# A change to a kernel

A Trainium2 kernel in Tile. Each change is traced through the code before it is run; then its result is given, and at the end why.

## The inputs

From the reference program:

~~~python
D_MODEL = 2048
BATCH = 1
SEQ = 256
DEPTH = 2
CTX_LEN = 256
GRID_W = 64
D_MIX = D_MODEL
D_CONV = D_MIX // 2
D_RET = D_MIX - D_CONV
RET_HEADS = 8
RET_HEAD_DIM = D_RET // RET_HEADS
CONV_WIDTH = 3
CHUNK = 128
D_IN = 4 * D_CONV + 4 * D_RET
ROPE_BASE = 10000.0
RET_DECAY_OFFSET = 5.0
EPS = 1e-6
DEPTH_2 = 1
HEAD_DIM = 128
MIX_WIDTH = D_MODEL
N_HEADS_TOTAL = MIX_WIDTH // HEAD_DIM
N_HEADS_SB = N_HEADS_TOTAL // 2
N_HEADS_DIL = N_HEADS_TOTAL - N_HEADS_SB
SB_WIDTH = N_HEADS_SB * HEAD_DIM
DIL_WIDTH = N_HEADS_DIL * HEAD_DIM
IN_WIDTH = 3 * (SB_WIDTH + DIL_WIDTH)
IN_SPLITS = (SB_WIDTH, 2 * SB_WIDTH, 3 * SB_WIDTH, 3 * SB_WIDTH + DIL_WIDTH, 3 * SB_WIDTH + 2 * DIL_WIDTH)
D_FF = -(-8 * D_MODEL // (3 * 256)) * 256
PLI_DIM = 256
BLOCK = 128
DIL_GROUPS = ((128, 1), (512, 4), (2048, 16))
NUM_BUCKETS = 32
MAX_DISTANCE = 2048
RMS_EPS = 1e-6
_first_inputs = second_inputs
_narrow_inputs = second_inputs
_drawn_inputs = setup_inputs
def setup_inputs(seed=0):
    out = dict(first_inputs(seed))
    for name, value in second_inputs(seed + 1).items():
        if name != "x":
            out[name + "_2"] = value
    return out
def setup_inputs(seed=0):
    import zlib
    import numpy as np
    out = dict(_drawn_inputs(seed))
    spreads = {}
    factors = {}
    for name, (base, spread) in spreads.items():
        noise = np.random.default_rng([zlib.crc32(name.encode()), seed]).standard_normal(out[name].shape)
        drawn = base * np.exp(spread * noise) if base else spread * noise
        out[name] = jnp.asarray(drawn.astype(out[name].dtype))
    for name, factor in factors.items():
        out[name] = (out[name] * factor).astype(out[name].dtype)
    return out
~~~

## The kernel

This version passes the check below. Parts that the changes do not touch are left out, as marked.

~~~python
import math
from contextlib import ExitStack
import numpy as np
import concourse.bass as bass
import concourse.tile as tile
from concourse import mybir
from concourse._compat import with_exitstack
F32 = mybir.dt.float32
F32R = mybir.dt.float32r
BF16 = mybir.dt.bfloat16
AF = mybir.ActivationFunctionType
ALU = mybir.AluOpType
AX = mybir.AxisListType
PSUM = bass.MemoryType.PSUM
DRAM = bass.MemoryType.DRAM
P = 128
D = 2048
KT = D // P
L = 256
DFF = 5632
FT = DFF // P
EPS = 1e-6
NEG = -1e30
PRI = 400
HOT = 1000
HS = 128.0 ** -0.5
PLACE = 224
STEP = 32
CA = {}
CR = {}
CB = {}
def _layout(d, spec):
    o = 0
    for n, w in spec:
        d[n] = (o, o + w)
        o += w
    return o
NCA = _layout(CA, [("ident", 128), ("ones", 128), ("pad", 2), ("nhalf", 8)])
NCR = _layout(CR, [("ropec", 256), ("ropes", 256), ("dabs", 128), ("dsg", 128), ("pos", 8)])
NCB = _layout(CB, [("negtri", 128), ("negones", 128), ("md", 128), ("cmul", 384),
                   ("onehot", 384), ("negm", 384)])
VEC_ROWS = [
# ... lines 43 to 78 left out
    mult = (d >= 0) * ((d <= 128) * 1.0 + (d % 4 == 0) + (d % 16 == 0))
# ... lines 80 to 92 left out
def blocks(w):
    r, n = w.shape
    return w.reshape(r // (2 * P), 2, P, n // 512, 512).transpose(3, 0, 2, 1, 4)
def mod_blocks(w):
    first = w[0, :, :2 * D].reshape(D, 2, 8, 256).transpose(0, 2, 1, 3).reshape(D, 2 * D)
    return np.concatenate([blocks(first), blocks(w[0, :, 2 * D:]), blocks(w[1])])
def features(a):
    t, f = a.shape
    return a.T.reshape(f // P, P, t).transpose(1, 0, 2)
# ... lines 102 to 117 left out
def arrange(v):
    return [
        ("x", features(v["x"][0])), ("ctx", features(v["ctx"][0])), ("vec", vectors(v)),
        ("w_mod", mod_blocks(v["w_mod"])), ("w_in", np.stack([blocks(w) for w in v["w_in"]])),
        ("ret_decay_f", v["ret_decay_f"]), ("ret_decay_b", v["ret_decay_b"]),
        ("w_out", np.stack([blocks(w) for w in v["w_out"]])), ("p", features(v["p_2"][0, 0])),
        ("w_in_2", blocks(v["w_in_2"][0])), ("w_out_2", blocks(v["w_out_2"][0])), ("rel_bias", v["rel_bias_2"]),
        ("w_gate_up", blocks(v["w_gate_up_2"][0])), ("w_down", blocks(v["w_down_2"][0])),
        ("w_pli_gate", blocks(v["w_pli_gate_2"][0])), ("w_pli_proj", blocks(v["w_pli_proj_2"][0]))]
@with_exitstack
def kernel_body(ctx: ExitStack, tc: tile.TileContext, x, cx, vec, w_mod, w_in, ret_decay_f, ret_decay_b,
# ... lines 129 to 133 left out
    def mk(pool, shape, tag, dt=F32, bufs=None):
        uid[0] += 1
        return pool.tile(shape, dt, tag=tag, name=f"{tag}_{uid[0]}", bufs=bufs)
    consts = ctx.enter_context(tc.tile_pool(name="consts", bufs=1))
    wraw = ctx.enter_context(tc.tile_pool(name="wraw", bufs=4))
    wsp = ctx.enter_context(tc.tile_pool(name="wsp", bufs=1))
    rp = ctx.enter_context(tc.tile_pool(name="rp", bufs=1))
    sm = ctx.enter_context(tc.tile_pool(name="sm", bufs=2))
    tb = ctx.enter_context(tc.tile_pool(name="tb", bufs=3))
    dram = ctx.enter_context(tc.tile_pool(name="dram", bufs=1, space=DRAM))
    ctx.enter_context(tc.manual_schedule(engines={mybir.EngineType.PE}))
    psm = ctx.enter_context(tc.tile_pool(name="psm", bufs=5, space=PSUM))
    pss = ctx.enter_context(tc.tile_pool(name="pss", bufs=3, space=PSUM))
    def main_ps():
        return mk(psm, [P, 512], "mm")
    def side_ps():
        return mk(pss, [P, 512], "sd")
    ca = mk(consts, [P, NCA], "ca")
    sqa = [mk(consts, [P, L], f"sqa{s}") for s in range(2)]
    vecs = mk(consts, [P, 3 * P], "vecs")
    nc.scalar.dma_start(out=vecs, in_=vec)
    nc.scalar.dma_start(out=ca, in_=kca)
    def C(name, rows=P):
        a, b = CA[name]
        return ca[:rows, a:b]
    ident, ones = C("ident"), C("ones")
    V = {}
    for g, rows in enumerate(VEC_ROWS):
        o = g * P
        for n, cnt in rows:
            V[n] = vecs[:, o:o + cnt]
            o += cnt
    def hot():
        return tc.high_priority(offset=HOT)
    def rsq(v, n, tag="rq"):
        r = mk(sm, [P, n], tag)
        with hot():
            nc.gpsimd.tensor_tensor(out=r, in0=v, in1=C("nhalf")[:, :n], op=ALU.pow)
        return r
    def mean_eps(ps, n, width):
        v = mk(sm, [P, n], "mv")
        with hot():
            nc.vector.tensor_scalar(out=v, in0=ps, scalar1=1.0 / width, scalar2=EPS, op0=ALU.mult, op1=ALU.add)
        return v
    def tok_sums(accs):
        ps = side_ps()
        for a, acc in enumerate(accs):
            for t in range(2):
                nc.tensor.matmul(ps[:, 2 * a + t:2 * a + t + 1], lhsT=acc[:, t * P:(t + 1) * P],
                                 rhs=ones[:, 0:1], start=True, stop=True)
        return ps[:, :2 * len(accs)]
    def bcast_rows(r, n, tag):
        ps = side_ps()
        for t in range(n):
            dg = mk(sm, [P, P], "dg")
            with hot():
                nc.vector.tensor_scalar(out=dg, in0=ident, scalar1=r[:, t:t + 1], scalar2=None, op0=ALU.mult)
            nc.tensor.matmul(ps[:, t * P:(t + 1) * P], lhsT=ones, rhs=dg, start=True, stop=True)
        o = mk(sm, [P, n * P], tag, bufs=1)
        with hot():
            nc.scalar.copy(out=o, in_=ps[:, :n * P])
        return o
    class Side:
        def __init__(self, act, rate, num=1, den=1, new=False):
            self.new = new
            self.gens, self.act, self.cap, self.rate, self.num, self.den, self.c = [], [], act, rate, num, den, 0
        def step(self):
# ... lines 201 to 204 left out
            for _ in range(self.rate):
                if len(self.act) < self.cap and self.gens:
                    self.act.insert(0 if self.new else len(self.act), self.gens.pop(0))
                if self.act and self.act[0] not in seen:
                    g = self.act.pop(0)
                    try:
                        next(g)
                        self.act.append(g)
                        seen.append(g)
                    except StopIteration:
                        pass
        def drain(self):
            n, self.num, self.den = (self.num, self.den), 1, 1
            while self.gens or self.act:
                self.step()
            self.num, self.den = n
    def pair(pool, n, tag):
        b = mk(pool, [P, 2, n], tag, F32R)
        return b[:, 0, :], b[:, 1, :], b
    pumps = []
    def pump():
        for q in pumps:
            q.step()
    pri = [0]
    turn = [0]
    WB = 3
# ... lines 231 to 238 left out
    def shifted(tag, at):
        b = mk(wsp, [P, 1024 + STEP // 4], tag, F32R)
        return b[:, at // 4:at // 4 + 1024].rearrange("p (a n) -> p a n", a=2)
    def split(raw, nk, width, at):
        ring[0] = (ring[0] + 1) % WB
        hi, lo = (shifted(f"{part}{ring[0]}", at)[:, :nk, :width] for part in ("whi", "wlo"))
        with tc.high_priority(offset=pri[0]):
            nc.scalar.copy(out=hi, in_=raw)
            nc.vector.tensor_tensor(out=lo, in0=raw, in1=hi, op=ALU.subtract)
        return hi, lo
    class Block:
        def __init__(self, w, cols, mov, T, mode, nk, dst=None):
            self.w, self.cols, self.mov, self.T, self.mode, self.nk = w, cols, mov, T, mode, nk
            self.done = 0
            self.dst = dst or self.room
            self.nt = [wd // P if mode == "fm" else T // P for _, wd in cols]
            self.wide = mode == "fm" and T == L
            self.ps = None
        def room(self, n):
            turn[0] = (turn[0] + 1) % KT
            return mk(rp, [P, L], f"b{turn[0]}")
        def load(self, kk, col):
            c0, wd = col
            raw = mk(wraw, [P, 2, 512], "raw")[:, :len(kk), :wd]
            nc.sync.dma_start(out=raw, in_=self.w[c0 // 512, kk[0] // 2][:, :, c0 % 512:c0 % 512 + wd])
            return split(raw, len(kk), wd, 0 if self.wide else STEP)
        def steps(self, kk, ahead=False):
            if self.ps is None:
                self.ps = [[main_ps() for _ in range(n)] for n in self.nt]
            T, d0 = self.T, self.done
            self.done += len(kk)
            whl = [self.load(kk, col) for col in self.cols] if ahead else None
            if ahead:
                yield
            for ci, col in enumerate(self.cols):
                hi, lo = whl[ci] if ahead else self.load(kk, col)
                for n in range(self.nt[ci]):
                    ps = self.ps[ci][n]
                    s = slice(n * P, (n + 1) * P)
                    for a, k in enumerate(kk):
                        xh, xl, xb = self.mov(k)
                        if self.wide:
                            tri = [(hi[:, a, s], xb[:, :, :T]), (lo[:, a, s], xh[:, :T])]
                            o = [ps, ps[:, :T]]
                        elif self.mode == "fm":
                            tri = [(hi[:, a, s], xh[:, :T]), (hi[:, a, s], xl[:, :T]), (lo[:, a, s], xh[:, :T])]
                            o = [ps[:, :T]] * 3
                        else:
                            tri = [(xh[:, s], hi[:, a, :]), (xh[:, s], lo[:, a, :]), (xl[:, s], hi[:, a, :])]
                            o = [ps[:, :col[1]]] * 3
                        for b, (l_, r_) in enumerate(tri):
                            nc.tensor.matmul(o[b], lhsT=l_, rhs=r_, start=d0 + a == 0 and b == 0,
                                             stop=d0 + a == self.nk - 1 and b == len(tri) - 1)
                    if self.wide and self.done == self.nk:
                        f = self.dst(n)
                        with hot():
                            nc.scalar.copy(out=f, in_=ps[:, T:])
                            nc.vector.tensor_tensor(out=f, in0=ps[:, :T], in1=f, op=ALU.add)
                        self.ps[ci][n] = f
                    yield
                if not ahead:
                    pump()
        def unit(self, kk):
            for _ in self.steps(kk):
                pass
        def run(self, korder):
            for a in range(0, len(korder), 2):
                self.unit(korder[a:a + 2])
            return self.ps
    p1 = ExitStack()
    ap_ = p1.enter_context(tc.tile_pool(name="ap", bufs=1, side="right", reuse_waits="tile"))
    big = p1.enter_context(tc.tile_pool(name="big", bufs=1))
    mk(big, [P, 72], "pad")
    t1 = p1.enter_context(tc.tile_pool(name="t1", bufs=1))
    st0 = ExitStack()
    wst = st0.enter_context(tc.tile_pool(name="wst", bufs=3))
    at = None
    cr = mk(t1, [P, NCR], "cr")
    def R_(name):
        a, b = CR[name]
        return cr[:, a:b]
    xr = [None] * KT
    cr_ = [None] * KT
    rb = [None, None]
    xin = []
    for s, src in enumerate((x, cx)):
        for a in range(2):
            tag = ("qT", "kT", "v", "big1")[2 * s + a]
            xi = mk(big if tag == "big1" else t1, [P, 8, L], tag)
            xin.append(xi)
            for b in (0, 4):
                tc.keep_in_program_order(nc.sync.dma_start(out=xi[:, b:b + 4, :],
                                                           in_=src[:, 8 * a + b:8 * a + b + 4, :]))
            for b in range(8):
                (xr, cr_)[s][8 * a + b] = xi[:, b, :]
    s2 = smalls["s2"][:, :2 * KT].rearrange("p (k v) -> p k v", v=2)
    nc.scalar.activation(out=s2[:, :, 0], in_=V["c"], func=AF.Silu)
    nc.scalar.activation(out=s2[:, :, 1], in_=V["cctx"], func=AF.Silu)
    s2w = mk(t1, [P, 4 * KT], "s2w")
    nc.vector.tensor_copy(out=s2w[:, :2 * KT], in_=smalls["s2"][:, :2 * KT])
    nc.vector.memset(s2w[:, 2 * KT:], 0.0)
    def squares(s):
        for g in range(4):
            sq = mk(ap_, [P, 1024], f"a{14 + g % 2}")
            nc.scalar.activation(out=sq, in_=xin[2 * s + g // 2][:, 4 * (g % 2):4 * (g % 2) + 4, :]
                                 .rearrange("p k t -> p (k t)"), func=AF.Square)
            acc = mk(tb, [P, L], "tmp") if g else sqa[s]
            nc.vector.tensor_reduce(out=acc, in_=sq.rearrange("p (k t) -> p t k", k=4), axis=AX.X, op=ALU.add)
            if g:
                nc.vector.tensor_tensor(out=sqa[s], in0=sqa[s], in1=acc, op=ALU.add)
    modc = [[smalls[f"mod{l}{v}"] for v in range(2)] for l in range(2)]
    def mod_bg(todo):
        for l, cols, nv in todo:
            for cb in cols:
                acc = [mk(t1, [P, 512], f"macc{v}") for v in range(nv)]
                for kc in range(0, KT, 2):
                    raw = mk(wraw, [P, 2, 512], "raw")
                    nc.sync.dma_start(out=raw, in_=w_mod[12 * l + cb, kc // 2])
                    for a in range(2):
                        for v in range(nv):
                            sc = s2[:, kc + a, v:v + 1]
                            if kc + a == 0:
                                nc.vector.tensor_scalar(out=acc[v], in0=raw[:, a, :], scalar1=sc,
                                                        scalar2=None, op0=ALU.mult)
                            else:
                                nc.vector.scalar_tensor_tensor(out=acc[v], in0=raw[:, a, :], scalar=sc,
                                                               in1=acc[v], op0=ALU.mult, op1=ALU.add)
                    yield
                for v in range(nv):
                    ps = side_ps()
                    for n in range(4):
                        nc.tensor.transpose(ps[:, n * P:(n + 1) * P], acc[v][:, n * P:(n + 1) * P], ident)
                    col = mk(sm, [P, 4], "mcol")
                    nc.vector.tensor_reduce(out=col, in_=ps.rearrange("p (n t) -> p n t", n=4), axis=AX.X, op=ALU.add)
                    mod_add(l, v, cb * 4, 4, col)
    def mod_add(l, v, t0, n, ps):
        nc.vector.scalar_tensor_tensor(out=modc[l][v][:, t0:t0 + n], in0=ps,
                                       scalar=1.0 if KT <= t0 < 2 * KT else 0.0,
                                       in1=V[f"bm{l}"][:, t0:t0 + n], op0=ALU.add, op1=ALU.add)
    rows = {}
    def mod0_cols(j, weave):
        pr = side_ps()
        for g in range(4):
            raws = []
            for a in range(2):
                raws.append(mk(wst if a else wraw, [P, 2, 512], "raw"))
                nc.sync.dma_start(out=raws[a], in_=w_mod[j, 2 * g + a])
            for q in range(4):
                k = 4 * g + q
                nc.tensor.matmul(pr[32 * q:32 * q + 32, :], lhsT=s2w[:, 2 * k:2 * k + 32], rhs=raws[q // 2][:, q % 2, :],
                                 start=g == 0, stop=g == 3, tile_position=(0, 32 * q))
            if g == 3:
                row = mk(t1, [P, 512], "macc0")
                nc.scalar.copy(out=row, in_=pr)
                rows[j] = row
            weave(j, g)
    def mod0_turn(j):
        ps = side_ps()
        for n in range(4):
            nc.tensor.transpose(ps[:, n * P:(n + 1) * P], rows[j][:, n * P:(n + 1) * P], ident)
        col = mk(sm, [P, 4, 2], "mcol")
        nc.vector.tensor_reduce(out=col, in_=ps.rearrange("p (n q r) -> p n r q", n=4, q=4)[:, :, 0:2, :], axis=AX.X,
                                op=ALU.add)
        for v in range(2):
            for a in range(2):
                mod_add(0, v, a * KT + 2 * j, 2, col[:, 2 * a:2 * a + 2, v])
            m = modc[0][v][:, KT + 2 * j:KT + 2 * j + 2]
            nc.vector.tensor_tensor(out=m, in0=m, in1=V["nw0"][:, 2 * j:2 * j + 2], op=ALU.mult)
    A = [None] * KT
    def put_split(dst, col, src):
        hi, lo = (d[:, col:col + src.shape[-1]] for d in dst[:2])
        nc.scalar.copy(out=hi, in_=src)
        nc.vector.tensor_tensor(out=lo, in0=src, in1=hi, op=ALU.subtract)
    def make_hx(l, k):
        A[k] = pair(ap_, 512, f"a{k}")
        for s, res in enumerate((xr, cr_)):
            sh, sc = modc[l][s][:, k:k + 1], modc[l][s][:, KT + k:KT + k + 1]
            hi, lo = (d[:, s * L:(s + 1) * L] for d in A[k][:2])
            u = mk(tb, [P, L], "tmp")
            nc.vector.scalar_tensor_tensor(out=u, in0=rb[s], scalar=sc, in1=res[k], op0=ALU.mult, op1=ALU.mult)
            nc.scalar.activation(out=hi, in_=u, func=AF.Identity, bias=sh)
            nc.vector.scalar_tensor_tensor(out=lo, in0=u, scalar=sh, in1=hi, op0=ALU.add, op1=ALU.subtract)
    lgt = {}
    def layer_tables(l):
        lg = []
        for d, src in enumerate((ret_decay_f, ret_decay_b)):
            e = mk(t1, [P, 8], f"lg{d}")
            nc.sync.dma_start(out=e, in_=src[l].partition_broadcast(P))
            nc.scalar.activation(out=e, in_=e, func=AF.Exp)
            nc.vector.tensor_scalar(out=e, in0=e, scalar1=-1.0, scalar2=None, op0=ALU.mult)
            lg.append(e)
        lx = mk(t1, [P, 3, 8], "lx")
        for d in range(2):
            nc.vector.tensor_scalar(out=lx[:, d, :], in0=lg[d], scalar1=float(P), scalar2=None, op0=ALU.mult)
        nc.vector.tensor_scalar(out=lx[:, 2, :], in0=lg[1], scalar1=-1.0, scalar2=None, op0=ALU.mult)
        lgt["lx"] = lx
        dec = mk(t1, [P, 4, 2, 8], "dec")
        o = CR["pos"][0]
        for q in range(4):
            for a in range(2):
                nc.vector.tensor_scalar(out=dec[:, q, a, :], in0=lg[q % 2],
                                        scalar1=cr[:, o + 2 * q + a:o + 2 * q + a + 1], scalar2=None,
                                        op0=ALU.mult)
        nc.scalar.activation(out=dec, in_=dec, func=AF.Exp)
        lgt["lg"], lgt["dec"] = lg, dec
    def retention(l, h, qT, kT, v, streams, Y):
        lgf, lgb = (e[:, h:h + 1] for e in lgt["lg"])
        dec = lgt["dec"]
        dm = mk(at, [P, 4, P], "dm")
# ... lines 448 to 456 left out
        nc.gpsimd.affine_select(out=eb, in_=eb, pattern=[[-1, P]], compare_op=ALU.is_ge,
                                fill=0.0, base=0, channel_multiplier=1)
        nc.vector.tensor_tensor(out=dm[:, 0, :], in0=dm[:, 0, :], in1=eb, op=ALU.add)
        nc.vector.tensor_copy(out=dm[:, 3, :], in_=dm[:, 0, :])
        ps = side_ps()
        for t in range(2):
            nc.tensor.transpose(ps[:, t * P:(t + 1) * P], kT[:, L + t * P:L + (t + 1) * P], ident)
        kc = mk(at, [P, 2, P], "kc", bufs=1)
        nc.scalar.copy(out=kc, in_=ps[:, :L].rearrange("p (t e) -> p t e", t=2))
        vw = mk(at, [P, 2, 2, P], "vw", bufs=1)
        for t in range(2):
# ... lines 468 to 470 left out
        yield
        ps = side_ps()
        for t in range(2):
            nc.tensor.matmul(ps[:, :L], lhsT=kc[:, t, :], rhs=vw[:, t].rearrange("p d e -> p (d e)"),
                             start=(t == 0), stop=(t == 1))
        st = mk(at, [P, L], "st")
        nc.scalar.copy(out=st, in_=ps[:, :L])
        yield
        for s in range(streams):
            q0 = s * L
            ps = side_ps()
            for t in range(2):
                nc.tensor.matmul(ps[:, t * L:(t + 1) * L], lhsT=kT[:, q0 + t * P:q0 + (t + 1) * P],
                                 rhs=qT[:, q0:q0 + L], start=True, stop=True)
            sc = mk(at, [P, 512], "sc")
            nc.vector.tensor_tensor(out=sc, in0=ps, in1=dm.rearrange("p a b -> p (a b)"), op=ALU.mult)
            if s == 0:
                pq = side_ps()
                for t in range(2):
                    nc.tensor.matmul(pq[:, t * L:(t + 1) * L], lhsT=qT[:, t * P:(t + 1) * P], rhs=st,
                                     start=True, stop=True)
            yield
            po = side_ps()
            for t in range(2):
                for jt in range(2):
# ... lines 496 to 498 left out
            o = mk(at, [P, 2, P], "o")
            nc.scalar.copy(out=o, in_=po[:, :L].rearrange("p (t e) -> p t e", t=2))
            if s == 0:
                for t in range(2):
                    for d in range(2):
                        nc.vector.scalar_tensor_tensor(out=o[:, t, :], in0=pq[:, t * L + d * P:t * L + (d + 1) * P],
                                                       scalar=dec[:, d, t, h:h + 1], in1=o[:, t, :],
                                                       op0=ALU.mult, op1=ALU.add)
            yield
            mv = mk(sm, [P, 2, 2], "rmv")
            with hot():
                for t in range(2):
                    bs = mk(sm, [P, 6], "bs")
                    nc.vector.bn_stats(out=bs, in_=o[:, t, :])
                    nc.vector.bn_aggr(out=mv[:, t, :], in_=bs)
                ve = mk(sm, [P, 2], "ve")
                nc.vector.tensor_scalar(out=ve, in0=mv[:, :, 1], scalar1=EPS, scalar2=None, op0=ALU.add)
                r = rsq(ve, 2, "rr")
                for t in range(2):
                    nc.vector.tensor_scalar(out=o[:, t, :], in0=o[:, t, :], scalar1=mv[:, t, 0:1],
                                            scalar2=r[:, t:t + 1], op0=ALU.subtract, op1=ALU.mult)
            yield
            pt = side_ps()
            for t in range(2):
                nc.tensor.transpose(pt[:, t * P:(t + 1) * P], o[:, t, :], ident)
            y = mk(rp, [P, L], f"{'ab'[s]}{8 + h}")
            nc.scalar.activation(out=y, in_=pt[:, :L], func=AF.Copy, scale=V[f"gn{l}"][:, h:h + 1])
            Y[s][8 + h] = y
            yield
    def spill(l, streams):
        xs = dram.tile([KT, P, streams * L], F32, tag=f"xs{l}", name=f"xs{l}")
        def go(res):
            for k in range(KT):
                for s in range(streams):
                    nc.sync.dma_start(out=xs[k, :, s * L:(s + 1) * L], in_=res[s][k])
                yield
        dmaq.gens.append(go([list(xr), list(cr_)]))
        return xs
    dmaq = Side(1, 2)
    def layer(l):
        nonlocal at
        streams = 2 if l == 0 else 1
        T = streams * L
        mov = lambda k: A[k]
        ks = list(range(KT))
        wl = w_in[l]
        Y = [[None] * KT, [None] * KT]
        attq = Side(2, 2 - l, new=l == 1)
        pumps.append(attq)
        def col(name, half):
            return {"h": 0, "b": 1024, "c": 2048, "z": 3072, "q": 4096, "k": 5120, "v": 6144, "r": 7168}[name] \
                + 512 * half
        def run(name, half, t, mode="fm", dst=None):
            return Block(wl, [(col(name, half), 512)], mov, t, mode, KT, dst).run(ks)[0]
        def evac(dst, ps, n0, scale, t):
            for n, p_ in enumerate(ps):
                nc.scalar.activation(out=dst[:, n0 + n, :t], in_=p_[:, :t], func=AF.Copy, scale=scale)
        def rope(dst):
            sw = mk(big, [P, 4, L], "big0")
            for b in range(4):
                nc.gpsimd.dma_start(out=sw[32 * b:32 * b + 32], in_=dst[32 * (b ^ 1):32 * (b ^ 1) + 32, :, :L])
            for u, nm in ((dst[:, :, :L], "ropec"), (sw, "ropes")):
                nc.vector.tensor_tensor(out=u, in0=u, in1=R_(nm).unsqueeze(1).broadcast_to([P, 4, L]), op=ALU.mult)
            nc.vector.tensor_tensor(out=dst[:, :, :L], in0=dst[:, :, :L], in1=sw, op=ALU.add)
        def qkv(g):
            nonlocal at
            if l == 0 and g == 0:
                b = Block(wl, [(col("k", 0), 512), (col("q", 0), 256)], mov, T, "fm", KT)
                b.ps = [[main_ps() for _ in range(4)], [main_ps(), side_ps()]]
                line = []
                rinv = []
                def more(n):
                    for _ in range(n if line else 0):
                        next(line[0][0])
                        line[0][1] -= 1
                        if not line[0][1]:
                            line.pop(0)
                def weave(j, g):
                    if j == 0:
                        if g == 1:
                            for s in range(2):
                                rinv.append(rsq(mean_eps(tok_sums([sqa[s]]), 2, D), 2, f"rq{s}"))
                        if g == 2:
                            for s in range(2):
                                rb[s] = bcast_rows(rinv[s], 2, f"rb{s}")
                    else:
                        more((2, 1, 2, 1)[g] if j > 1 else (0, 1, 2, 1)[g])
                    if g == 3:
                        mod0_turn(j)
                        for k in (2 * j, 2 * j + 1):
                            make_hx(l, k)
                        line.append([b.steps([2 * j, 2 * j + 1], True), 6])
                        next(line[-1][0])
                        if j == 5:
                            nc.sync.dma_start(out=cr, in_=kcr)
                for j in range(KT // 2):
                    mod0_cols(j, weave)
                while line:
                    more(1)
                kT, qT = mk(t1, [P, 4, 512], "kT"), mk(t1, [P, 4, T], "qT")
                evac(kT, b.ps[0], 0, HS, 512)
                evac(qT, b.ps[1], 0, 1.0, T)
                st0.close()
                at = p1.enter_context(tc.tile_pool(name="at", bufs=2, reuse_waits="tile"))
                rope(kT)
                pumps.append(modq)
                pumps.append(dmaq)
                pri[0] = PRI
                layer_tables(l)
                evac(qT, Block(wl, [(col("q", 0) + 256, 256)], mov, T, "fm", KT).run(ks)[0], 2, 1.0, T)
                rope(qT)
                ps = run("v", g, 512, "tm")
                v = mk(t1, [P, 4, 512], "v")
                for t in range(4):
                    nc.scalar.copy(out=v[:, t, :], in_=ps[t])
            else:
                kT = mk(t1, [P, 4, 512], "kT")
                if g == 0:
                    b = Block(wl, [(col("k", 0), 512)], mov, 512, "fm", KT)
                    for j in range(KT // 2):
                        for k in (2 * j, 2 * j + 1):
                            with tc.high_priority(offset=PRI):
                                make_hx(l, k)
                        b.unit([2 * j, 2 * j + 1])
                    rest["xs"] = spill(l, streams)
                    layer_tables(l)
                    ps = b.ps[0]
                else:
                    ps = run("k", g, 512)
                evac(kT, ps, 0, HS, 512)
                rope(kT)
                ps = run("v", g, 512, "tm")
                v = mk(t1, [P, 4, 512], "v")
                for t in range(4):
                    nc.scalar.copy(out=v[:, t, :], in_=ps[t])
                qT = mk(t1, [P, 4, T], "qT")
                ps = run("q", g, T, dst=lambda n: qT[:, n, :])
                if l == 0:
                    evac(qT, ps, 0, 1.0, T)
                rope(qT)
            if l == 1:
                attq.gens.append(iter([None] * 2))
            for h in range(4):
                attq.gens.append(retention(l, 4 * g + h, qT[:, h], kT[:, h], v[:, :, h * P:(h + 1) * P],
                                           streams, Y))
        rest = {}
        def conv_hc(g):
            ch = mk(big, [P, 4, 2, L + 2], "big1")
            nc.vector.memset(ch[:, :, :streams, 0:1], 0.0)
            nc.vector.memset(ch[:, :, :streams, L + 1:L + 2], 0.0)
            ps = run("h", g, T, dst=lambda n: ch[:, n, 0, 1:L + 1])
            for n in range(4 if l == 0 else 0):
                nc.scalar.copy(out=ch[:, n, :streams, 1:L + 1], in_=ps[n][:, :T].rearrange("p (s t) -> p s t", t=L))
            ps = run("c", g, T)
            for n in range(4):
                m = ch[:, n, :streams, 1:L + 1]
# ... lines 655 to 657 left out
        def conv_b(g, ch):
            cv = [[None] * 2 for _ in range(4)]
            for n in range(4):
                f = 4 * g + n
                cw = lambda w: V[f"cw{l}"][:, w * 8 + f:w * 8 + f + 1]
                for s in range(streams):
                    y = mk(rp, [P, L], f"{'ab'[s]}{f}")
                    nc.scalar.activation(out=y, in_=ch[:, n, s, 0:L], func=AF.Copy, scale=cw(0))
                    for w in (1, 2):
                        nc.vector.scalar_tensor_tensor(out=y, in0=ch[:, n, s, w:w + L], scalar=cw(w), in1=y,
                                                       op0=ALU.mult, op1=ALU.add)
                    Y[s][f] = y
            ps = run("b", g, T)
            for n in range(4):
                f = 4 * g + n
                for s in range(streams):
                    nc.vector.tensor_tensor(out=Y[s][f], in0=ps[n][:, s * L:(s + 1) * L], in1=Y[s][f], op=ALU.mult)
                    sq_acc(Y[s][f], sqa[s], f == 0)
        def gate_ret(g):
            ps = run("r", g, T)
            while any(Y[s][8 + 4 * g + n] is None for n in range(4) for s in range(streams)):
                attq.step()
            for n in range(4):
                for s in range(streams):
                    y = Y[s][8 + 4 * g + n]
                    z = mk(tb, [P, L], "tmp")
                    nc.scalar.activation(out=z, in_=ps[n][:, s * L:(s + 1) * L], func=AF.Silu)
                    nc.vector.tensor_tensor(out=y, in0=y, in1=z, op=ALU.mult)
        def gate_conv(g, rc):
            ps = run("z", g, T)
            for n in range(4):
                f = 4 * g + n
                for s in range(streams):
                    z = mk(tb, [P, L], "tmp")
                    nc.scalar.activation(out=z, in_=ps[n][:, s * L:(s + 1) * L], func=AF.Silu)
                    nc.vector.tensor_tensor(out=z, in0=z, in1=rc[s], op=ALU.mult)
                    nc.vector.scalar_tensor_tensor(out=Y[s][f], in0=Y[s][f], scalar=V[f"cn{l}"][:, f:f + 1], in1=z,
                                                   op0=ALU.mult, op1=ALU.mult)
# ... lines 696 to 702 left out
        def conv_norm():
            for s in range(streams):
                m = mean_eps(tok_sums([sqa[s]]), 2, 1024)
                yield
                r = rsq(m, 2)
                rc[s] = bcast_rows(r, 2, f"rb{s}")
                yield
        attq.gens.append(conv_norm())
        gate_conv(0, rc)
        attq.drain()
# ... lines 713 to 715 left out
        B = {}
        for j, k in enumerate(korder):
            B[k] = pair(ap_, 512, f"a{j}")
            for s in range(streams):
                put_split(B[k], s * L, Y[s][k])
        dmaq.drain()
        def reload():
            for k in range(KT):
                for s in range(streams):
                    y = mk(rp, [P, L], f"{'ab'[s]}{k}")
                    nc.sync.dma_start(out=y, in_=rest["xs"][k, :, s * L:(s + 1) * L] if l else (x, cx)[s][:, k, :])
                    (xr, cr_)[s][k] = y
                yield
        dmaq.gens.append(reload())
        for cb in range(4):
            if l == 0 and cb == 2:
                next(fill)
            ps = Block(w_out[l], [(cb * 512, 512)], lambda k: B[k], T, "fm", KT).run(korder)[0]
            for n in range(4):
                k = 4 * cb + n
                for s in range(streams):
                    y = (xr, cr_)[s][k]
                    with hot():
                        nc.vector.scalar_tensor_tensor(out=y, in0=ps[n][:, s * L:(s + 1) * L],
                                                       scalar=modc[l][s][:, 2 * KT + k:2 * KT + k + 1], in1=y,
                                                       op0=ALU.mult, op1=ALU.add)
                    if l == 0:
                        with hot():
                            sq_acc(y, sqa[s], k == 0)
                    else:
                        sq_acc(y, sqa[0], k == 0)
                        sq_acc(y, sqa[1], k == 0, V["fn"][:, k:k + 1])
    def sq_acc(src, acc, init, scale=1.0):
        if init:
            nc.scalar.activation(out=acc, in_=src, func=AF.Square, scale=scale)
        else:
            q = mk(tb, [P, L], "tmp")
            nc.scalar.activation(out=q, in_=src, func=AF.Square, scale=scale)
            nc.vector.tensor_tensor(out=acc, in0=acc, in1=q, op=ALU.add)
    zd = dram.tile([L, D], F32, tag="zd", name="zd")
    def pli_proj():
        pin = mk(at, [P, 2, L], "sc")
        nc.gpsimd.dma_start(out=pin, in_=p_2)
        pt = mk(big, [P, 4, L], "big0", F32R)
        for k in range(2):
            put_split((pt[:, 2 * k, :], pt[:, 2 * k + 1, :]), 0, pin[:, k, :])
        yield
        for cb_ in range(4):
            b = Block(w_pli_proj, [(cb_ * 512, 512)], lambda k: (pt[:, 2 * k, :], pt[:, 2 * k + 1, :], None), L, "tm", 2)
            if cb_ == 0:
                b.ps = [[side_ps(), side_ps()]]
            for t, _ in enumerate(b.steps([0, 1])):
                z = mk(at, [P, 512], "sc")
                nc.scalar.copy(out=z, in_=b.ps[0][t])
                nc.gpsimd.dma_start(out=zd[t * P:(t + 1) * P, cb_ * 512:(cb_ + 1) * 512], in_=z)
                yield
    modq = Side(1, 1, 2, 3)
    modq.gens.append(mod_bg([(0, range(8, 12), 2), (1, range(0, 8), 2)]))
    fill = pli_proj()
    squares(0)
# ... lines 776 to 781 left out
    for _ in range(3):
        next(fill)
    with hot():
        m = [mean_eps(tok_sums([sqa[s]]), 2, D) for s in range(2)]
    for _ in range(2):
        next(fill)
    for s in range(2):
        rb[s] = bcast_rows(rsq(m[s], 2), 2, f"rb{s}")
    for _ in fill:
        pass
    modq.num, modq.den = 1, 3
    modq.gens.append(mod_bg([(1, range(8, 12), 1)]))
    layer(1)
    modq.drain()
# ... lines 796 to 798 left out
    hp = p2.enter_context(tc.tile_pool(name="hp", bufs=1, reuse_waits="tile"))
    p3 = ExitStack()
    op_ = p3.enter_context(tc.tile_pool(name="op", bufs=1, reuse_waits="tile"))
    c2 = p3.enter_context(tc.tile_pool(name="c2", bufs=1, reuse_waits="tile"))
    qp = p3.enter_context(tc.tile_pool(name="qp", bufs=2, reuse_waits="tile"))
    a2 = p3.enter_context(tc.tile_pool(name="a2", bufs=4, reuse_waits="tile"))
    def scaled_split(dst, src, col):
        hi, lo = dst[:2]
        nc.scalar.activation(out=hi, in_=src, func=AF.Copy, scale=col)
        nc.vector.scalar_tensor_tensor(out=lo, in0=src, scalar=col, in1=hi, op0=ALU.mult, op1=ALU.subtract)
    def hl(pool, tag):
        return pair(pool, L, tag)
    fl = mk(hp, [P, KT], "fl")
    ss8 = mk(hp, [P, 2, 4], "ss8")
# ... lines 813 to 815 left out
    H = [hl(hp, f"h{k}") for k in range(KT)]
    with hot():
        for k in range(KT):
            scaled_split(H[k], xr[k], fl[:, k:k + 1])
    cb = mk(c2, [P, NCB], "cb")
    nc.sync.dma_start(out=cb, in_=kcb)
    def B_(name, rows=P):
        u, v = CB[name]
        return cb[:rows, u:v]
# ... lines 825 to 827 left out
    def prologue():
        for _ in range(4):
            yield
        sums = tok_sums(sqa)
        r1 = rsq(mean_eps(sums[:, 0:2], 2, D), 2)
        with hot():
            m2 = mk(sm, [P, 2], "mv2")
            nc.vector.tensor_scalar(out=m2, in0=sums[:, 2:4], scalar1=1.0 / D, scalar2=None, op0=ALU.mult)
            for _ in range(2):
                nc.vector.tensor_tensor(out=m2, in0=m2, in1=r1, op=ALU.mult)
            nc.vector.tensor_scalar(out=m2, in0=m2, scalar1=EPS, scalar2=None, op0=ALU.add)
            nc.vector.tensor_tensor(out=r12, in0=rsq(m2, 2, "rq2"), in1=r1, op=ALU.mult)
        yield
        yield
        rbs[12] = bcast_rows(r12, 2, "rb1")
        rbs[1] = bcast_rows(r1, 2, "rb0")
        for k in range(KT):
            nc.vector.scalar_tensor_tensor(out=xr[k], in0=xr[k], scalar=V["fn"][:, k:k + 1], in1=rbs[1],
# ... lines 846 to 848 left out
        nc.gpsimd.dma_start(out=rel, in_=rel_bias)
        ps = side_ps()
        nc.tensor.matmul(ps[:8, :384], lhsT=rel, rhs=B_("onehot", 32), start=True, stop=True)
        bv = mk(c2, [8, 384], "bv")
        nc.vector.tensor_tensor(out=bv, in0=ps[:8, :384], in1=B_("negm", 8), op=ALU.add)
        bvd = dram.tile([8, 384], F32, tag="bvd", name="bvd")
        nc.gpsimd.dma_start(out=bvd, in_=bv)
        bvx = dram.tile([8, P, 384], F32, tag="bvx", name="bvx")
# ... lines 857 to 860 left out
    O = [None] * KT
    def head_out(po, f, h):
        ss = mk(a2, [P, 2], "hss")
        for t in range(2):
            jk = mk(a2, [P, P], "jk", bufs=1)
            nc.scalar.activation(out=jk, in_=po[:, t * P:(t + 1) * P], func=AF.Square,
                                 scale=1.0 if f is None else f[:, t:t + 1], accum_out=ss[:, t:t + 1])
        r = rsq(mean_eps(ss, 2, P), 2)
# ... lines 869 to 880 left out
    def diag2(u):
        return u.rearrange("p (b t) -> p b t", t=P)[:, 0:3:2, :]
    def stick(h, qT, kT, n, vh):
        ps = side_ps()
        nc.tensor.matmul(ps[:, :L], lhsT=kT[:, :P], rhs=qT, start=True, stop=True)
# ... lines 886 to 914 left out
        yield from head_out(po, None, h)
    def dilated(h, qT, kT, n, vh):
        ps = side_ps()
        nc.tensor.matmul(ps[:, :L], lhsT=qT[:, P:], rhs=kT, start=True, stop=True)
# ... lines 919 to 937 left out
        nc.scalar.copy(out=pT, in_=pt[:, :384])
# ... lines 939 to 951 left out
    ks = list(range(KT))
    mov = lambda k: H[k]
# ... lines 954 to 970 left out
    F = {}
    def project(w, mov, korder, split_at):
        for cbs in ((0, 1), (2,), (3,)):
            b = Block(w, [(cb_ * 512, 512) for cb_ in cbs], mov, L, "tm", len(korder))
# ... lines 975 to 1027 left out
    def x_stats(b):
        for k in range(KT):
            sq_acc(xr[k], sqa[0], k == 0)
        b.run(ks[:4])
        m = mean_eps(tok_sums(sqa[:1]), 2, D)
        b.run(ks[4:8])
        return rsq(m, 2)
    sideq.cap, sideq.rate = 4, 2
    project(w_out_2, lambda k: O[k], [0, 1, 2, 3, 8, 9, 10, 11, 4, 5, 6, 7, 12, 13, 14, 15], 12)
    def gate(j):
        return Block(w_gate_up, [(j * 512, 512)], mov, L, "fm", KT)
    def up(j):
        return Block(w_gate_up, [(DFF + j * 512, 512)], mov, L, "fm", KT)
# ... lines 1041 to 1048 left out
    fp = p4.enter_context(tc.tile_pool(name="fp", bufs=1, reuse_waits="tile"))
    G = [hl(fp, f"f{f}") for f in range(FT)]
# ... lines 1051 to 1056 left out
        ps = (second.ps if j == 0 else up(j).run(ks))[0]
# ... lines 1058 to 1065 left out
    pp = p5.enter_context(tc.tile_pool(name="pp", bufs=2, reuse_waits="tile"))
# ... lines 1067 to 1070 left out
    def x_rows(k):
        ps = side_ps()
        for t in range(2):
            for a in range(2):
                nc.tensor.transpose(ps[:, t * L + a * P:t * L + (a + 1) * P], xr[k + a][:, t * P:(t + 1) * P], ident)
        nc.scalar.copy(out=xt[:, :, k * P:(k + 2) * P], in_=ps.rearrange("p (t c) -> p t c", t=2))
# ... lines 1077 to 1080 left out
    def last_out(b):
        c0, wd = b.cols[0]
        for t in range(2):
            for c_ in range(0, wd, L):
                s = slice(c0 + c_, c0 + c_ + L)
                g = mk(pp, [P, L], "g", bufs=4)
                with hot():
                    nc.scalar.activation(out=g, in_=b.ps[0][t][:, c_:c_ + L], func=AF.Sigmoid, scale=rp2[:, t:t + 1])
                    nc.vector.tensor_tensor(out=g, in0=g, in1=z[:, t, s], op=ALU.mult)
                    nc.vector.tensor_tensor(out=g, in0=g, in1=xt[:, t, s], op=ALU.add)
                nc.sync.dma_start(out=out[t * P:(t + 1) * P, s], in_=g)
# ... lines 1092 to 1097 left out
_OUTS = [((1, 256, 2048), "float32")]
def kernel(**inputs):
# ... lines 1100 to 1108 left out
    for name, a in items:
        a = _np.ascontiguousarray(a)
        arrays[f"in_{name}_dram"] = a
        args.append(nc.dram_tensor(f"in_{name}_dram", a.shape, _mybir.dt.from_np(a.dtype), kind="ExternalInput").ap())
    for i, (shape, dtype) in enumerate(_OUTS):
        dt = _mybir.dt.from_np(_np.dtype(dtype))
        args.append(nc.dram_tensor(f"out_{i}_dram", shape, dt, kind="ExternalOutput").ap())
# ... lines 1116 to 1121 left out
~~~

## The check

Each version is built for the chip and then run in the instruction-level simulator with its race detector on. The run must end, and the outputs must be finite and agree with the reference within bounds. A version can fail by a data race, a semaphore race, a deadlock, NaN or inf, wrong values, a read of memory that it has not written, or a refusal by the build. The simulator fills memory that was never written with NaN and refuses most reads of bytes that still belong to an earlier tile. Tile gives a tile its slot at its first write; tiles of one tag take their slots in the order in which the code first writes them, while other ready work may be reordered; a deadlock over slots is found when the kernel is built.

## Change 1, to the kernel above

~~~diff
--- before.py
+++ after.py
@@ -320,6 +320,7 @@
     xr = [None] * KT
     cr_ = [None] * KT
     rb = [None, None]
+    rin = [None, None]
     xin = []
     for s, src in enumerate((x, cx)):
         for a in range(2):
@@ -338,14 +339,19 @@
     nc.vector.tensor_copy(out=s2w[:, :2 * KT], in_=smalls["s2"][:, :2 * KT])
     nc.vector.memset(s2w[:, 2 * KT:], 0.0)
     def squares(s):
+        ps = [main_ps() for _ in range(2)]
         for g in range(4):
-            sq = mk(ap_, [P, 1024], f"a{14 + g % 2}")
-            nc.scalar.activation(out=sq, in_=xin[2 * s + g // 2][:, 4 * (g % 2):4 * (g % 2) + 4, :]
-                                 .rearrange("p k t -> p (k t)"), func=AF.Square)
-            acc = mk(tb, [P, L], "tmp") if g else sqa[s]
-            nc.vector.tensor_reduce(out=acc, in_=sq.rearrange("p (k t) -> p t k", k=4), axis=AX.X, op=ALU.add)
-            if g:
-                nc.vector.tensor_tensor(out=sqa[s], in0=sqa[s], in1=acc, op=ALU.add)
+            sq = mk(ap_, [P, 4, L], f"a{8 + 4 * s + g}")
+            nc.scalar.activation(out=sq, in_=xin[2 * s + g // 2][:, 4 * (g % 2):4 * (g % 2) + 4, :], func=AF.Square)
+            for k in range(4):
+                for t in range(2):
+                    nc.tensor.matmul(ps[t][:, 0:1], lhsT=sq[:, k, t * P:(t + 1) * P], rhs=ones[:, 0:1],
+                                     start=g + k == 0, stop=g + k == 6)
+        v = mk(sm, [P, 2], "mv")
+        for t in range(2):
+            nc.vector.tensor_scalar(out=v[:, t:t + 1], in0=ps[t][:, 0:1], scalar1=1.0 / D, scalar2=EPS, op0=ALU.mult,
+                                    op1=ALU.add)
+        rin[s] = rsq(v, 2, f"rq{s}")
     modc = [[smalls[f"mod{l}{v}"] for v in range(2)] for l in range(2)]
     def mod_bg(todo):
         for l, cols, nv in todo:
@@ -381,7 +387,8 @@
         for g in range(4):
             raws = []
             for a in range(2):
-                raws.append(mk(wst if a else wraw, [P, 2, 512], "raw"))
+                pool, tag = ((wst, "raw"), (wraw, "raw"), (big, "big0"))[(0, 1, 0, 2, 0, 1, 0, 1)[2 * g + a]]
+                raws.append(mk(pool, [P, 2, 512], tag))
                 nc.sync.dma_start(out=raws[a], in_=w_mod[j, 2 * g + a])
             for q in range(4):
                 k = 4 * g + q
@@ -389,7 +396,8 @@
                                  start=g == 0, stop=g == 3, tile_position=(0, 32 * q))
             if g == 3:
                 row = mk(t1, [P, 512], "macc0")
-                nc.scalar.copy(out=row, in_=pr)
+                with hot():
+                    nc.scalar.copy(out=row, in_=pr)
                 rows[j] = row
             weave(j, g)
     def mod0_turn(j):
@@ -566,7 +574,6 @@
                 b = Block(wl, [(col("k", 0), 512), (col("q", 0), 256)], mov, T, "fm", KT)
                 b.ps = [[main_ps() for _ in range(4)], [main_ps(), side_ps()]]
                 line = []
-                rinv = []
                 def more(n):
                     for _ in range(n if line else 0):
                         next(line[0][0])
@@ -574,25 +581,25 @@
                         if not line[0][1]:
                             line.pop(0)
                 def weave(j, g):
-                    if j == 0:
-                        if g == 1:
-                            for s in range(2):
-                                rinv.append(rsq(mean_eps(tok_sums([sqa[s]]), 2, D), 2, f"rq{s}"))
-                        if g == 2:
-                            for s in range(2):
-                                rb[s] = bcast_rows(rinv[s], 2, f"rb{s}")
-                    else:
+                    if j == 0 and g in (1, 2):
+                        rb[g - 1] = bcast_rows(rin[g - 1], 2, f"rb{g - 1}")
+                    if j > 0:
                         more((2, 1, 2, 1)[g] if j > 1 else (0, 1, 2, 1)[g])
                     if g == 3:
-                        mod0_turn(j)
-                        for k in (2 * j, 2 * j + 1):
-                            make_hx(l, k)
                         line.append([b.steps([2 * j, 2 * j + 1], True), 6])
                         next(line[-1][0])
+                        with hot():
+                            mod0_turn(j)
+                            for k in (2 * j, 2 * j + 1):
+                                make_hx(l, k)
                         if j == 5:
                             nc.sync.dma_start(out=cr, in_=kcr)
                 for j in range(KT // 2):
                     mod0_cols(j, weave)
+                more(2)
+                q2 = Block(wl, [(col("q", 0) + 256, 256)], mov, T, "fm", KT)
+                q2.ps = [[side_ps(), side_ps()]]
+                q2.run(ks[:2])
                 while line:
                     more(1)
                 kT, qT = mk(t1, [P, 4, 512], "kT"), mk(t1, [P, 4, T], "qT")
@@ -605,7 +612,7 @@
                 pumps.append(dmaq)
                 pri[0] = PRI
                 layer_tables(l)
-                evac(qT, Block(wl, [(col("q", 0) + 256, 256)], mov, T, "fm", KT).run(ks)[0], 2, 1.0, T)
+                evac(qT, q2.run(ks[2:])[0], 2, 1.0, T)
                 rope(qT)
                 ps = run("v", g, 512, "tm")
                 v = mk(t1, [P, 4, 512], "v")
~~~

### Trace

1. The hunks, in order.
- `rin = [None, None]` holds the two rsq results.
- `squares` now writes `[P, 4, L]` tiles under tags a8 to a15. It sums them on PE into column 0 of two `main_ps` banks, then writes an "mv" tile and `rin[s]`.
- `mod0_cols` draws raws from wst, wraw or big0, and its row copy becomes hot.
- `rinv` goes. `weave` broadcasts rb[0] at g=1 and rb[1] at g=2 of j=0, and calls the ahead load before `mod0_turn` and `make_hx`, which become hot.
- After the j loop come `more(2)`, a new Block `q2` on two `side_ps` banks, and its first unit. The later `evac` finishes `q2` with `ks[2:]`.

2. `squares` flags. `start=g + k == 0` is true only at g=0, k=0; `stop=g + k == 6` only at g=3, k=3. A middle trip such as g=1, k=2 has neither. Each t has 16 matmuls: one start, one stop. Does a start for t=1 clear t=0's bits? The Trainium skill's PSUM page says a first matmul clears the bits of its whole 2 KiB bank in its quadrants. Here `ps = [main_ps() for _ in range(2)]` gives each t its own bank, so the interleaved groups stay apart.

3. `squares` operands. lhsT is `sq[:, k, t * P:(t + 1) * P]`, [128,128] F32; rhs is `ones[:, 0:1]`, F32; the result is [128,1] with tokens on partitions, the layout of `tok_sums`. The sum covers 4×4 = 16 feature tiles, or 2048 features, and the scale is 1/D plus EPS. Each `tensor_scalar` has one PSUM input and writes its own column of v before `rsq(v, 2, ...)` on GpSimd reads SBUF only. The value is the old mean.

4. Tags a8 to a15. `sq` is 4·256·4 = 4096 B; `pair(ap_, 512, ...)` is 2·512·4 = 4096 B. All eight already exist as A tiles, so nothing grows. For s=0 they are a8 to a11, for s=1 a12 to a15. `make_hx` first needs a8 at j=4, long after PE has read it; Tile orders that reuse.

5. Who still needs the old `sqa` contents? The readers in `weave` are removed. The next printed use is `sq_acc(Y[s][f], sqa[s], f == 0)`, whose first call writes without reading. Nothing reads `sqa` earlier in the printed lines. The call of `squares` for s=1 falls in omitted lines after `squares(0)`; the old `weave` needed sqa[1] at the same point, so the new read of rin[1], at j=0 g=2, comes no earlier than the old one at g=1.

6. PSUM main slots. The two calls use four banks, released after the `tensor_scalar` reads. `b.ps` then needs five of five. Its first writes come at j=1, behind the squares matmuls on PE, and the releases depend only on earlier work.

7. Raw pools. The index row gives g=0: wst, wraw; g=1: wst, big0; g=2: wst, wraw; g=3: wst, wraw. wst is used four times per j on three slots, wraw three times plus two block loads on four slots. Each shape is [P,2,512], 4096 B, equal to `sw` in "big0". Every reuse waits for PE matmuls already issued earlier in program order. The next "big0" user is `rope`, after the loop; `pli_proj` also comes later. wst's last readers, at j=7 g=3, precede `st0.close()`.

8. Does loading a block before `make_hx` read a stale A[k]? `steps` with ahead only loads, splits and yields at `next`; `self.mov(k)` is evaluated on resumption, through `more` at j+1, or after the loop for j=7. By then A[k] is set. PE waits for the hi and lo writes by tracked dependency.

9. Split ring, WB=3. Each block has six steps: four for k, two for q. At j=1 `more` takes 0+1+2+1 = 4; at j=2 the first 2 finish block 0 and 4 more go to block 1. When block j loads, block j-1 has only its column-1 steps left. If block j-1 holds ring slots r and r+1, block j takes r+2 and r. Slot r belonged to the finished column 0. Thus no split waits on a matmul placed later on PE.

10. `q2` with the ring: after j=7, block 6 has 2 steps left and block 7 six. `more(2)` finishes block 6 exactly and pops it. Block 7 holds two slots; `q2` takes the third, block 6's column 1, whose matmuls are now all issued. Without `more(2)` this would be a cycle; with it, the question closes.

11. Side banks: three exist. Does `q2` starve someone? One belongs to `b.ps[1][1]`, and `q2` takes two, previously pr(7) and the turn bank, freed by the row copy and the reduce. While all three are held, the remaining `more(1)` calls need no side bank. `evac(qT, b.ps[1], ...)` frees one before modq is pumped. In `q2.run(ks[2:])` there are 7 pumps at rate 2/3, about 5 modq steps; `mod_bg` reaches transposes only after 8 yields. Even then one bank is free. attq has no generators until the heads are queued, so its pump does nothing here; lines of `step` are omitted.

12. At j=0 the side order is pr, rb0, rb1, turn: the fourth waits for rb0's copy, whose inputs are earlier work. The `b` side tile takes its slot only at its first write in j=2, at the last step of block 0, leaving two for pr and turn afterwards.

13. `q2` accumulation. `done` goes 0 to 2, then `run(ks[2:])` continues to 16; start occurs only at d0+a = 0, stop at 15. T=512 is not wide, so each bank is written in full. The result `[0]` is two tiles for qT rows 2 and 3. It reads A only, so the reuse of xin's "kT" and "qT" slots by `evac` meets no reader in `q2`.

14. The hot blocks. Could priority put a consumer before its producer? The dependencies of `row`, col, mod and u are on tracked tiles, PE keeps its program order, and tags keep their write order. `make_hx` does not read the block's split. rb[0] and rb[1] are set at g=1 and g=2, before g=3.

15. Weighing: no fault was met. The riskiest access is `q2`'s early load and its two side banks; `more(2)` and the earlier `evac` of `b.ps[1]` close it. Residual risk lies in scheduling over slots and the omitted lines. The forecast is that the version passes.

Verdict before the run: it passes the check (chance of passing: 86 in 100).

### Result

The version passed the check. It also gave the right result on a Trainium2 chip.

## Why change 1 passed

A near version deadlocked:

~~~text
DeadlockException: Deadlock detected!
Tile lg0_1471_8416 (needed by I-8417, InstDMACopy from kernel.py::434) is waiting for a slot of tag 'lg0' of pool 't1' (bufs=1); all of that tag's slots are held by lg0_257_1222.
Tile lg1_1472_8420 (needed by I-8421, InstDMACopy from kernel.py::434) is waiting for a slot of tag 'lg1' of pool 't1' (bufs=1); all of that tag's slots are held by lg1_258_1226.
Tile whi0_252_1150 (needed by I-1152, InstTensorCopy from kernel.py::246) is waiting for a slot of tag 'whi0' of pool 'wsp' (bufs=1); all of that tag's slots are held by whi0_233_1075.
[cut]
~~~

From that version to this one:

~~~diff
--- before.py
+++ after.py
@@ -600,5 +600,5 @@
                 q2 = Block(wl, [(col("q", 0) + 256, 256)], mov, T, "fm", KT)
                 q2.ps = [[side_ps(), side_ps()]]
-                q2.run(ks[:4])
+                q2.run(ks[:2])
                 while line:
                     more(1)
@@ -613,5 +613,5 @@
                 pri[0] = PRI
                 layer_tables(l)
-                evac(qT, q2.run(ks[4:])[0], 2, 1.0, T)
+                evac(qT, q2.run(ks[2:])[0], 2, 1.0, T)
                 rope(qT)
                 ps = run("v", g, 512, "tm")
~~~

The tightest place is the ring of `split`: `WB = 3`, `wsp` has `bufs=1`, and PE keeps program order under `manual_schedule`. After the j loop, block 6 has 2 steps left and block 7 has 6. `more(2)` finishes block 6. Block 7 then holds two of the three ring slots, and its matmuls are traced only in `while line:`.

`q2.run(ks[:2])` is one unit, so it makes one split. That split takes the third slot, last read by block 6's column 1, whose matmuls already stand earlier on PE.

The near version had `q2.run(ks[:4])`: two units, two splits. The second split needs the slot of block 7's column 0. Its readers come later on PE than the second unit's matmuls, which need that split. This is a cycle.

The message agrees: `whi0_252_1150`, needed by an InstTensorCopy, waits for `whi0_233_1075`. That these are `q2`'s second split and block 7's column 0 is likely, since the message names no blocks. The lg0 and lg1 waits are likely downstream, and the message is cut. The rule comes from the code's ring and PE order; the message confirms it.

The trace in hindsight. The forecast was right. Step 10 decided it: `more(2)` leaves one free ring slot and `q2`'s first unit uses it. It did not say that a second unit would close a cycle; the near run shows that.

Step 7 is false in "Every reuse waits for PE matmuls already issued": the raws of block loads are read by `nc.scalar.copy` and `tensor_tensor` in `split`, not by PE. Its counts hold: wst four, wraw three, big0 one per j.

Recounted and sound: 4 then 6 steps of `more`, 7 pumps, 8 yields, 16 feature tiles. Step 5's placing of the second `squares` call and step 11's pump rate rested on left-out lines. The pass settles the doubts over side banks and slots for this build.

To carry over. When a unit of work is moved ahead of matmuls still to be issued on an engine kept in program order, count the ring slots those matmuls hold: only as many new splits may be issued before them as there are slots whose readers already stand earlier on that engine.
